# ScalarE log/exp path for the RMS-norm scale, activation-table awareness in the list scheduler, and the constant row load split in two

A Trainium2 kernel in Tile, reviewed for correctness before it was run.

## The reference

~~~python
import jax, jax.numpy as jnp
from jax import lax
import numpy as np
D_MODEL = 1024
BATCH = 1
SEQ = 256
DEPTH = 2
HEAD_DIM = 64
NSA_HEADS = 8
NSA_KV_GROUPS = 2
NSA_HPG = NSA_HEADS // NSA_KV_GROUPS
MOBA_HEADS = 8
CMP_STRIDE = 16
CMP_LEN = 2 * CMP_STRIDE
CMP_HIDDEN = 128
SEL_BLOCK = 64
SEL_TOPK = 16
WINDOW = 512
MOBA_BLOCK = 256
MOBA_TOPK = 3
Q_CHUNK = 128
ROPE_THETA = 10000.0
D_FF = -(-8 * D_MODEL // (3 * 256)) * 256
NEG = -1e30
FORCE_SCORE = 1e4
NSA_QW = NSA_HEADS * HEAD_DIM
NSA_KVW = NSA_KV_GROUPS * HEAD_DIM
NSA_GATEW = NSA_HEADS * 3
MOBA_W = MOBA_HEADS * HEAD_DIM
BRANCH_GATEW = 2 * D_MODEL
IN_SPLITS = (NSA_QW, NSA_KVW, NSA_KVW, NSA_KVW, NSA_KVW, NSA_KVW, NSA_KVW, NSA_GATEW, MOBA_W, MOBA_W, MOBA_W, BRANCH_GATEW)
IN_COLS = NSA_QW + 6 * NSA_KVW + NSA_GATEW + 3 * MOBA_W + BRANCH_GATEW
kernel_name = "nsa_moba_gated_hybrid_trunk"
def rms_norm(x, g, eps=1e-6):
    x32 = x.astype(jnp.float32)
    y = x32 * lax.rsqrt(jnp.mean(x32 * x32, axis=-1, keepdims=True) + eps)
    return y.astype(x.dtype) * g
def rope_angles(pos):
    inv = 1.0 / (ROPE_THETA ** (jnp.arange(0, HEAD_DIM, 2, dtype=jnp.float32) / HEAD_DIM))
    ang = pos.astype(jnp.float32)[..., None] * inv
    return jnp.cos(ang), jnp.sin(ang)
def apply_rope(x, cos, sin):
    cos = cos.astype(x.dtype)
    sin = sin.astype(x.dtype)
    x1, x2 = jnp.split(x, 2, axis=-1)
    return jnp.concatenate([x1 * cos - x2 * sin, x2 * cos + x1 * sin], axis=-1)
def masked_softmax(s, mask):
    s = jnp.where(mask, s.astype(jnp.float32), NEG)
    return jnp.where(mask, jax.nn.softmax(s, axis=-1), 0.0)
def _heads(t, n):
    b, s, _ = t.shape
    return t.reshape(b, s, n, HEAD_DIM).transpose(0, 2, 1, 3)
def nsa_mixer(q, k_cmp, v_cmp, k_slc, v_slc, k_win, v_win, gate_logits, positions, cos, sin,
              q_gain, k_gain, cmp_pe, ck_w1, ck_w2, cv_w1, cv_w2):
    B, S, _ = q.shape
    G, HPG, DH = NSA_KV_GROUPS, NSA_HPG, HEAD_DIM
    scale = DH ** -0.5
    cs, sn = cos[:, None], sin[:, None]
    q = apply_rope(rms_norm(_heads(q, NSA_HEADS), q_gain), cs, sn).reshape(B, G, HPG, S, DH)
    k_slc = apply_rope(rms_norm(_heads(k_slc, G), k_gain), cs, sn)
    k_win = apply_rope(rms_norm(_heads(k_win, G), k_gain), cs, sn)
    v_slc = _heads(v_slc, G)
    v_win = _heads(v_win, G)
    n_cmp = S // CMP_STRIDE - 1
    def blocks(t):
        tc = t.reshape(B, G, S // CMP_STRIDE, CMP_STRIDE, DH)
        blk = jnp.concatenate([tc[:, :, :-1], tc[:, :, 1:]], axis=3) + cmp_pe
        return blk.reshape(B, G, n_cmp, CMP_LEN * DH)
    k_c = jax.nn.gelu(blocks(_heads(k_cmp, G)) @ ck_w1) @ ck_w2
    v_c = jax.nn.gelu(blocks(_heads(v_cmp, G)) @ cv_w1) @ cv_w2
    cmp_start = jnp.arange(n_cmp) * CMP_STRIDE
    cmp_end = cmp_start + CMP_LEN - 1
    cos_c, sin_c = rope_angles(positions[:, cmp_end])
    k_c = apply_rope(rms_norm(k_c, k_gain), cos_c[:, None], sin_c[:, None])
    n_sb = S // SEL_BLOCK
    n_pick = min(SEL_TOPK, n_sb)
    sel_start = jnp.arange(n_sb) * SEL_BLOCK
    overlap = ((cmp_start[:, None] < sel_start[None, :] + SEL_BLOCK) &
               (cmp_start[:, None] + CMP_LEN > sel_start[None, :])).astype(jnp.float32)
    k_sb = k_slc.reshape(B, G, n_sb, SEL_BLOCK, DH)
    v_sb = v_slc.reshape(B, G, n_sb, SEL_BLOCK, DH)
    k_wp = jnp.pad(k_win, ((0, 0), (0, 0), (WINDOW, 0), (0, 0)))
    v_wp = jnp.pad(v_win, ((0, 0), (0, 0), (WINDOW, 0), (0, 0)))
    gates = jax.nn.sigmoid(gate_logits).reshape(B, S, G, HPG, 3).transpose(0, 2, 3, 1, 4)
    bi = jnp.arange(B)[:, None, None, None]
    gi = jnp.arange(G)[None, :, None, None]
    blk_id = jnp.arange(n_sb)
    def chunk(ci):
        s0 = ci * Q_CHUNK
        t = s0 + jnp.arange(Q_CHUNK)
        qc = lax.dynamic_slice_in_dim(q, s0, Q_CHUNK, axis=3)
        s_c = jnp.einsum('bghqd,bgnd->bghqn', qc, k_c) * scale
        p_c = masked_softmax(s_c, cmp_end[None, :] <= t[:, None])
        o_c = jnp.einsum('bghqn,bgnd->bghqd', p_c.astype(v_c.dtype), v_c)
        imp = jnp.einsum('bghqn,nj->bgqj', p_c, overlap)
        forced = (blk_id[None, :] == 0) | (blk_id[None, :] == (t // SEL_BLOCK)[:, None])
        imp = jnp.where(forced, FORCE_SCORE, imp)
        imp = jnp.where(sel_start[None, :] <= t[:, None], imp, NEG)
        _, idx = lax.top_k(imp, n_pick)
        kg = k_sb[bi, gi, idx]
        vg = v_sb[bi, gi, idx].reshape(B, G, Q_CHUNK, n_pick * SEL_BLOCK, DH)
        tok = idx[..., None] * SEL_BLOCK + jnp.arange(SEL_BLOCK)
        m_s = (tok <= t[:, None, None]).reshape(B, G, 1, Q_CHUNK, n_pick * SEL_BLOCK)
        s_s = jnp.einsum('bghqd,bgqnkd->bghqnk', qc, kg).reshape(B, G, HPG, Q_CHUNK, n_pick * SEL_BLOCK) * scale
        p_s = masked_softmax(s_s, m_s)
        o_s = jnp.einsum('bghqm,bgqmd->bghqd', p_s.astype(vg.dtype), vg)
        kw = lax.dynamic_slice_in_dim(k_wp, s0, Q_CHUNK + WINDOW, axis=2)
        vw = lax.dynamic_slice_in_dim(v_wp, s0, Q_CHUNK + WINDOW, axis=2)
        kpos = s0 - WINDOW + jnp.arange(Q_CHUNK + WINDOW)
        m_w = (kpos[None, :] <= t[:, None]) & (kpos[None, :] > t[:, None] - WINDOW) & (kpos[None, :] >= 0)
        s_w = jnp.einsum('bghqd,bgkd->bghqk', qc, kw) * scale
        p_w = masked_softmax(s_w, m_w)
        o_w = jnp.einsum('bghqk,bgkd->bghqd', p_w.astype(vw.dtype), vw)
        gc = lax.dynamic_slice_in_dim(gates, s0, Q_CHUNK, axis=3)
        return gc[..., 0:1] * o_c + gc[..., 1:2] * o_s + gc[..., 2:3] * o_w
    out = lax.map(chunk, jnp.arange(S // Q_CHUNK))
    return out.transpose(1, 0, 4, 2, 3, 5).reshape(B, S, NSA_HEADS * DH)
def moba_mixer(q, k, v, cos, sin, q_gain, k_gain):
    B, S, _ = q.shape
    H, DH, MB = MOBA_HEADS, HEAD_DIM, MOBA_BLOCK
    scale = DH ** -0.5
    cs, sn = cos[:, None], sin[:, None]
    q = apply_rope(rms_norm(_heads(q, H), q_gain), cs, sn)
    k = apply_rope(rms_norm(_heads(k, H), k_gain), cs, sn)
    v = _heads(v, H)
    n_blk = -(-S // MB)
    pad = n_blk * MB - S
    k_p = jnp.pad(k, ((0, 0), (0, 0), (0, pad), (0, 0)))
    v_p = jnp.pad(v, ((0, 0), (0, 0), (0, pad), (0, 0)))
    k_blk = k_p.reshape(B, H, n_blk, MB, DH)
    v_blk = v_p.reshape(B, H, n_blk, MB, DH)
    k_mean = jnp.mean(k_blk.astype(jnp.float32), axis=3).astype(k.dtype)
    n_pick = min(MOBA_TOPK, n_blk)
    bi = jnp.arange(B)[:, None, None, None]
    hi = jnp.arange(H)[None, :, None, None]
    blk_id = jnp.arange(n_blk)
    def chunk(ci):
        s0 = ci * Q_CHUNK
        t = s0 + jnp.arange(Q_CHUNK)
        own = s0 // MB
        qc = lax.dynamic_slice_in_dim(q, s0, Q_CHUNK, axis=2)
        gate = jnp.einsum('bhqd,bhnd->bhqn', qc, k_mean).astype(jnp.float32)
        _, idx = lax.top_k(jnp.where(blk_id < own, gate, NEG), n_pick)
        m_sel = jnp.repeat(idx < own, MB, axis=-1)
        kg = k_blk[bi, hi, idx]
        vg = v_blk[bi, hi, idx].reshape(B, H, Q_CHUNK, n_pick * MB, DH)
        s_sel = jnp.einsum('bhqd,bhqnkd->bhqnk', qc, kg).reshape(B, H, Q_CHUNK, n_pick * MB) * scale
        ko = lax.dynamic_slice_in_dim(k_p, own * MB, MB, axis=2)
        vo = lax.dynamic_slice_in_dim(v_p, own * MB, MB, axis=2)
        s_own = jnp.einsum('bhqd,bhkd->bhqk', qc, ko) * scale
        m_own = jnp.broadcast_to((own * MB + jnp.arange(MB))[None, :] <= t[:, None], s_own.shape)
        p = masked_softmax(jnp.concatenate([s_sel, s_own], axis=-1),
                           jnp.concatenate([m_sel, m_own], axis=-1)).astype(v.dtype)
        return (jnp.einsum('bhqm,bhqmd->bhqd', p[..., :n_pick * MB], vg) +
                jnp.einsum('bhqk,bhkd->bhqd', p[..., n_pick * MB:], vo))
    out = lax.map(chunk, jnp.arange(S // Q_CHUNK))
    return out.transpose(1, 0, 3, 2, 4).reshape(B, S, H * DH)
def setup_inputs(seed: int = 0) -> dict:
    key = jax.random.key(seed)
    ks = jax.random.split(key, 24)
    def nrm(k, shape, s):
        return jax.random.normal(k, shape, jnp.float32) * s
    L, D, DH = DEPTH, D_MODEL, HEAD_DIM
    positions = (jnp.arange(SEQ, dtype=jnp.int32)[None, :] +
                 jax.random.randint(ks[2], (BATCH, 1), 0, 1024, dtype=jnp.int32)).astype(jnp.int32)
    return {
        "x": nrm(ks[0], (BATCH, SEQ, D), 1.0),
        "c": nrm(ks[1], (BATCH, D), 1.0),
        "positions": positions,
        "w_ada": nrm(ks[3], (L, D, 6 * D), 0.5 * D ** -0.5),
        "b_ada": nrm(ks[4], (L, 6 * D), 0.02),
        "norm_mix": 1.0 + nrm(ks[5], (L, D), 0.02),
        "norm_ffn": 1.0 + nrm(ks[6], (L, D), 0.02),
        "w_in": nrm(ks[7], (L, D, IN_COLS), D ** -0.5),
        "nsa_q_gain": 1.0 + nrm(ks[8], (L, DH), 0.02),
        "nsa_k_gain": 1.0 + nrm(ks[9], (L, DH), 0.02),
        "nsa_cmp_pe": nrm(ks[10], (L, CMP_LEN, DH), 0.1),
        "nsa_cmp_k_w1": nrm(ks[11], (L, CMP_LEN * DH, CMP_HIDDEN), (CMP_LEN * DH) ** -0.5),
        "nsa_cmp_k_w2": nrm(ks[12], (L, CMP_HIDDEN, DH), CMP_HIDDEN ** -0.5),
        "nsa_cmp_v_w1": nrm(ks[13], (L, CMP_LEN * DH, CMP_HIDDEN), (CMP_LEN * DH) ** -0.5),
        "nsa_cmp_v_w2": nrm(ks[14], (L, CMP_HIDDEN, DH), CMP_HIDDEN ** -0.5),
        "moba_q_gain": 1.0 + nrm(ks[15], (L, DH), 0.02),
        "moba_k_gain": 1.0 + nrm(ks[16], (L, DH), 0.02),
        "w_up_nsa": nrm(ks[17], (L, NSA_QW, D), NSA_QW ** -0.5),
        "w_up_moba": nrm(ks[18], (L, MOBA_W, D), MOBA_W ** -0.5),
        "w_out": nrm(ks[19], (L, D, D), D ** -0.5),
        "w_ffn_in": nrm(ks[20], (L, D, 2 * D_FF), D ** -0.5),
        "w_ffn_out": nrm(ks[21], (L, D_FF, D), D_FF ** -0.5),
    }
def reference(x, c, positions, w_ada, b_ada, norm_mix, norm_ffn, w_in,
              nsa_q_gain, nsa_k_gain, nsa_cmp_pe, nsa_cmp_k_w1, nsa_cmp_k_w2,
              nsa_cmp_v_w1, nsa_cmp_v_w2, moba_q_gain, moba_k_gain,
              w_up_nsa, w_up_moba, w_out, w_ffn_in, w_ffn_out):
    cos, sin = rope_angles(positions)
    split_at = np.cumsum(IN_SPLITS)[:-1].tolist()
    for l in range(DEPTH):
        ada = jax.nn.silu(c) @ w_ada[l] + b_ada[l]
        sh_m, sc_m, g_m, sh_f, sc_f, g_f = jnp.split(ada[:, None, :], 6, axis=-1)
        h = rms_norm(x, norm_mix[l]) * (1.0 + sc_m) + sh_m
        (q_a, kc_a, vc_a, ks_a, vs_a, kw_a, vw_a, g_a,
         q_b, k_b, v_b, g_br) = jnp.split(h @ w_in[l], split_at, axis=-1)
        y_a = nsa_mixer(q_a, kc_a, vc_a, ks_a, vs_a, kw_a, vw_a, g_a, positions, cos, sin,
                        nsa_q_gain[l], nsa_k_gain[l], nsa_cmp_pe[l], nsa_cmp_k_w1[l],
                        nsa_cmp_k_w2[l], nsa_cmp_v_w1[l], nsa_cmp_v_w2[l])
        y_b = moba_mixer(q_b, k_b, v_b, cos, sin, moba_q_gain[l], moba_k_gain[l])
        gate_a, gate_b = jnp.split(jax.nn.sigmoid(g_br), 2, axis=-1)
        merged = gate_a * (y_a @ w_up_nsa[l]) + gate_b * (y_b @ w_up_moba[l])
        x = x + g_m * (merged @ w_out[l])
        h = rms_norm(x, norm_ffn[l]) * (1.0 + sc_f) + sh_f
        gt, up = jnp.split(h @ w_ffn_in[l], 2, axis=-1)
        x = x + g_f * ((jax.nn.silu(gt) * up) @ w_ffn_out[l])
    return x
_drawn_inputs = setup_inputs
def setup_inputs(seed=0):
    import zlib
    import numpy as np
    out = dict(_drawn_inputs(seed))
    spreads = {}
    factors = {'norm_mix': 8.0,
     'norm_ffn': 6.443,
     'nsa_q_gain': 8.0,
     'nsa_k_gain': 8.0,
     'nsa_cmp_pe': 8.0,
     'moba_q_gain': 8.0,
     'moba_k_gain': 8.0}
    for name, (base, spread) in spreads.items():
        noise = np.random.default_rng([zlib.crc32(name.encode()), seed]).standard_normal(out[name].shape)
        drawn = base * np.exp(spread * noise) if base else spread * noise
        out[name] = __import__('jax').numpy.asarray(drawn.astype(out[name].dtype))
    for name, factor in factors.items():
        out[name] = (out[name] * factor).astype(out[name].dtype)
    return out
~~~

## The kernel before

This version passed the check below.

Parts that the change does not touch are left out, as marked.

~~~python
from collections import deque
import concourse.bass as bass
import concourse.tile as tile
from concourse import mybir
from concourse.masks import make_identity
F32 = mybir.dt.float32
F32R = mybir.dt.float32r
BF16 = mybir.dt.bfloat16
I32 = mybir.dt.int32
AF = mybir.ActivationFunctionType
ALU = mybir.AluOpType
AX = mybir.AxisListType
PSUM = bass.MemoryType.PSUM
P = 128
NEG = -1e30
EPS = 1e-6
INV_FREQ = [
    1.0, 0.7498942017555237, 0.5623413324356079, 0.4216965138912201, 0.3162277638912201,
    0.23713736236095428, 0.17782793939113617, 0.1333521455526352, 0.10000000149011612,
    0.07498941570520401, 0.05623412877321243, 0.04216964915394783, 0.03162277862429619,
    0.0237137358635664, 0.017782794311642647, 0.01333521492779255, 0.009999999776482582,
    0.007498942315578461, 0.005623413249850273, 0.0042169648222625256, 0.003162277862429619,
# ... lines 23 to 26 left out
TWO_PI = 6.283185307179586
# ... lines 28 to 40 left out
class Val:
    def __init__(self, kind, view, name, dt):
        self.kind, self.view, self.slot, self.name, self.dt = kind, view, kind.slots[0], name, dt
        self.hist, self.ops, self.left, self.end, self.placed = [], 0, 0, 0.0, False
# ... lines 45 to 53 left out
class Ref:
# ... lines 55 to 69 left out
    def of(self, part):
        return self if part is None else Ref(self.val, self.fn, (self.part or ()) + (part,))
def AP(x):
    return x.ap() if isinstance(x, Ref) else x
def cols(x):
    n = 1
    for d in AP(x).shape[1:]:
        n *= d
    return n
class Op:
    def __init__(self, no, alts, key):
        self.no, self.alts, self.key = no, alts, key
        self.preds, self.succs, self.acc, self.new = {}, [], [], []
        self.bytes = 0
        self.level = 0.0
        self.stage, self.first, self.boost = None, False, 0.0
    def rank(self, e):
        return self.level + self.boost + (FIRST if self.first and e != "PE" else 0.0)
FIRST = 1000.0
LAT = {"PE": 0.24, "DVE": 0.09, "ACT": 0.09, "POOL": 0.2, "SP": 0.0, "Q": 0.0}
SIZE = {F32: 4, F32R: 4, BF16: 2, I32: 4}
class Program:
    WAIT = 1.0
    BIAS = {"DVE": 0.6, "POOL": 0.5}
    def __init__(self, nc):
        self.nc, self.ops, self.kinds, self.key, self.open, self.allvals = nc, [], {}, 0.0, None, []
        self.stage, self.first, self.boost = "", False, 0.0
    def slots(self, kind, aps, cells=None, psum=False):
        self.kinds[kind] = Kind([Slot(a, cells[i] if cells else [Cell()]) for i, a in enumerate(aps)], psum)
    def val(self, kind, view=lambda a: a, dt=None, spare=False):
        k = self.kinds[kind]
        v = Val(k, view, kind, dt)
        v.spare = spare
        k.queue.append(v)
        self.allvals.append(v)
        return Ref(v, lambda a: a)
    def touch(self, op, ref, write):
        if not isinstance(ref, Ref):
            return
        v, part = ref.val, ref.part or ()
        if v.ops == 0:
            assert write, "read before it is written"
            op.new.append(v)
        keep = []
        for h in v.hist:
            o, p, w = h
            n = min(len(p), len(part))
            if p[:n] == part[:n] and (w or write) and o is not op:
                op.preds[o.no] = o
            if not (write and p[:len(part)] == part):
                keep.append(h)
        keep.append((op, part, write))
        v.hist = keep
        if v not in op.acc:
            op.acc.append(v)
            v.ops += 1
    def ahead(self, on=True):
# ... lines 127 to 132 left out
        return Ahead()
    def op(self, alts, reads, writes, nbytes=0):
        if self.open is not None and list(alts) == ["PE"]:
            op = self.open
# ... lines 137 to 156 left out
    def levels(self):
# ... lines 158 to 161 left out
        for k in self.kinds.values():
            vs = list(k.queue)
            n = len(k.slots)
            for a, b in zip(vs, vs[n:]):
                if a.hist and b.hist:
                    last = max(h[0].no for h in a.hist)
                    first = b.first.no
                    if last < first:
                        soft.setdefault(last, []).append(self.ops[first])
        for op in reversed(self.ops):
            c = min(c for c, _ in op.alts.values()) + (op.bytes / 385e3 + 2.0 if op.bytes else 0.0)
            e = next(iter(op.alts))
            best = 0.0
            for s in op.succs:
                best = max(best, s.level + (0.0 if e in s.alts else LAT[e]))
            for s in soft.get(op.no, ()):
                best = max(best, s.level)
            op.level = best + c + op.key
    def order(self):
        for op in self.ops:
            for v in op.new:
                v.first = op
        for k in self.kinds.values():
            k.queue = deque(sorted((v for v in k.queue if v.ops), key=lambda v: v.first.no))
            for v in k.queue:
                v.left = v.ops
        self.levels()
        npred = {op.no: len(op.preds) for op in self.ops}
        rt = {op.no: {} for op in self.ops}
        free = {e: 0.0 for e in LAT}
        dma = 0.0
        ready = [op for op in self.ops if not npred[op.no]]
        out = []
        eps = {"PE": 0.08, "DVE": 0.05, "ACT": 0.05, "POOL": 0.05, "SP": 0.0, "Q": 0.0}
        ends = {}
        def place(op):
            t = 0.0
            taken = {}
            picks = []
            if any(not v.placed for v in op.acc if v not in op.new):
                return None
            for v in op.new:
                k = v.kind
                i = taken.get(id(k), 0)
                if len(k.queue) <= i or k.queue[i] is not v:
                    return None
                taken[id(k)] = i + 1
                best = None
                for s in k.slots:
                    if any(c.busy or id(c) in taken for c in s.cells) or (s.spare and not v.spare):
                        continue
                    f = max(c.free_at for c in s.cells)
                    if best is None or f < best[0]:
                        best = (f, s)
                    if k.inturn:
                        break
                if best is None:
                    return None
                for c in best[1].cells:
                    taken[id(c)] = 1
                t = max(t, best[0])
                picks.append(best[1])
            return t, picks
        loads = deque(op.no for op in self.ops if "SP" in op.alts)
        issued = set()
        while len(out) < len(self.ops):
# ... lines 228 to 231 left out
            for op in ready:
                if "SP" in op.alts and op.no != loads[0] and self.ops[loads[0]].stage == "lead":
                    continue
                pl = place(op)
                if pl is None:
                    continue
                for e, (c, _) in op.alts.items():
                    est = max(free[e], pl[0],
                              max((f if q == e else f + LAT[q] for f, q in rt[op.no].values()), default=0.0))
                    per.setdefault(e, []).append((est, op, pl[1], c))
            self.done, self.ready = out, ready
            assert per, "stuck"
            for e, cs in per.items():
                t0 = min(c[0] for c in cs)
                if e == "SP":
                    pick = min(cs, key=lambda c: (max(c[0], free[e] + 0.3), c[1].no))
                else:
                    pick = max((c for c in cs if c[0] <= t0 + eps[e]), key=lambda c: (c[1].rank(e), -c[1].no))
                    if pick[3] > 1.0 and e != "PE":
                        soon = [c for c in cs if c[0] < t0 + self.WAIT * pick[3]
                                and c[1].rank(e) > pick[1].rank(e) + 5.0]
                        if soon:
                            pick = min(soon, key=lambda c: (c[0], -c[1].rank(e)))
                if best is None or pick[0] < best[0]:
                    best = (pick[0], e, pick[1], pick[2], pick[3])
            t, e, op, picks, c = best
            if len(op.alts) > 1:
                done = {x: next(y[0] for y in per[x] if y[1] is op) + op.alts[x][0] for x in op.alts}
                e = min(done, key=lambda x: done[x] + self.BIAS.get(x, 0.0))
                c = op.alts[e][0]
                t = done[e] - c
            for v, s in zip(op.new, picks):
                v.kind.queue.popleft()
                v.slot, v.placed = s, True
                for cell in s.cells:
                    cell.busy = True
            if op.bytes:
                free[e] = t + c
                if e == "SP":
                    dma = max(dma, t + c + 0.5) + op.bytes / 385e3
                    end = dma + 2.0
                else:
                    end = t + c + 6.5
            else:
                free[e] = t + c
                end = t + c
            ends[op.no] = end
            for v in op.acc:
                v.left -= 1
                v.end = max(v.end, end + LAT[e])
                if v.left == 0:
                    for cell in v.slot.cells:
# ... lines 284 to 287 left out
            for s in op.succs:
                npred[s.no] -= 1
                rt[s.no][op.no] = (end, e if not op.bytes else "SP")
                if not npred[s.no]:
                    ready.append(s)
            out.append((t, e, op))
        self.rt, self.ends = rt, ends
        self.span = max(ends.values())
        self.trace = [(t, e, op, op.alts[e][0]) for t, e, op in out]
        return out
# ... lines 298 to 303 left out
class Engines:
    def __init__(self, prog):
        self.p, self.nc = prog, prog.nc
    def raw(self, eng, cost, fn, reads, writes):
        self.p.op({eng: (cost, [fn])}, reads, writes)
    @staticmethod
    def _psum(*rs):
        return any(isinstance(r, Ref) and r.val.kind.psum for r in rs)
    def _vec(self, engs, n, two, fn, reads, writes, psum=False, extra=0.0):
        alts = {}
        for e in engs:
# ... lines 315 to 317 left out
            else:
                alts[e] = (0.3 + n * (2.7e-3 if two else 2.0e-3) + extra, [lambda: fn(self.nc.gpsimd)])
        self.p.op(alts, reads, writes)
    def tt(self, out, a, b, op, engs=("DVE",)):
        self._vec(engs, cols(out), True, lambda v: v.tensor_tensor(AP(out), AP(a), AP(b), op=op), [a, b], [out])
    def stt(self, out, a, s, b, op0, op1, accum=None):
        kw = {} if accum is None else {"accum_out": accum}
        n = cols(out)
        self._vec(("DVE",), n, True,
                  lambda v: v.scalar_tensor_tensor(AP(out), AP(a), AP(s), AP(b), op0=op0, op1=op1,
                                                   **{k: AP(x) for k, x in kw.items()}),
                  [a, s, b], [out] + list(kw.values()), extra=0.08 if kw else 0.0)
    def ttr(self, out, a, b, op0, op1, init, accum):
        self._vec(("DVE",), cols(out), True,
                  lambda v: v.tensor_tensor_reduce(AP(out), AP(a), AP(b), 1.0, init, op0, op1, AP(accum)),
                  [a, b], [out, accum], extra=0.08)
    def ts(self, out, a, s1, s2, op0, op1=None, engs=("DVE",)):
        kw = {} if op1 is None else {"op1": op1}
        self._vec(engs, cols(out), False,
                  lambda v: v.tensor_scalar(AP(out), AP(a), AP(s1), AP(s2), op0=op0, **kw),
                  [a, s1, s2], [out], psum=self._psum(a))
    def copy(self, out, a, engs=("DVE",)):
        self._vec(engs, cols(out), False, lambda v: v.tensor_copy(AP(out), AP(a)), [a], [out], psum=self._psum(a))
    def reduce(self, out, a, op, negate=False):
        kw = {"negate": True} if negate else {}
        self._vec(("DVE",), cols(a), True, lambda v: v.tensor_reduce(AP(out), AP(a), op=op, axis=AX.X, **kw),
                  [a], [out])
    def recip(self, out, a):
        self._vec(("DVE",), cols(out), True, lambda v: v.reciprocal(AP(out), AP(a)), [a], [out])
    def act(self, out, a, func, scale=None, bias=None, accum=None):
        kw, reads = {}, [a]
        c = (0.17 if self._psum(a) else 0.215) + cols(out) / 1200
        if scale is not None:
            kw["scale"] = scale
            reads.append(scale)
            c += 0.08 if isinstance(scale, Ref) else 0.0
        if bias is not None:
            kw["bias"] = bias
            reads.append(bias)
            c += 0.08
        writes = [out]
        if accum is not None:
            kw["accum_out"] = accum
            writes.append(accum)
            c += 0.2
        self.p.op({"ACT": (c, [lambda: self.nc.scalar.activation(AP(out), AP(a), func,
                                                                 **{k: AP(x) for k, x in kw.items()})])},
                  reads, writes)
    def evac(self, out, a):
        n = cols(out)
        self.p.op({"ACT": (0.17 + n / 1200, [lambda: self.nc.scalar.activation(AP(out), AP(a), AF.Copy)]),
                   "DVE": (0.155 + n / 960, [lambda: self.nc.vector.tensor_copy(AP(out), AP(a))])}, [a], [out])
    def mm(self, out, lhsT, rhs, start, stop, cost=None):
        if cost is None:
            n = cols(rhs)
            full = str(AP(lhsT).dtype) == str(F32)
            cost = (4 * n / 2400 + 0.006) if full else n / 2400 + 0.0135
        self.p.op({"PE": (cost, [lambda: self.nc.tensor.matmul(AP(out), AP(lhsT), AP(rhs), start=start, stop=stop)])},
                  [lhsT, rhs], [out])
    def tr(self, out, a, ident):
        self.p.op({"PE": (0.109, [lambda: self.nc.tensor.transpose(AP(out), AP(a), AP(ident))])}, [a, ident], [out])
    def dma(self, out, src, q="SP"):
        o = AP(out)
        n = SIZE[o.dtype]
        for d in o.shape:
            n *= d
        eng = {"SP": self.nc.sync, "POOL": self.nc.gpsimd}[q]
        self.p.op({q: (0.07 if q == "SP" else 0.6, [lambda: eng.dma_start(AP(out), AP(src))])},
                  [src], [out], nbytes=max(n, 60000))
WHOLE = (0, 2, 4, 6)
WHOLE_UNITS = {(0, c, 1) for c in (2328, 2840, 3352)}
ADA_PACE = [(0.4, 2.5, 1.0), (0.4, 1.2, 0.6)]
LEAD_KEY = 3.0
HBOOST = (20.0, 20.0)
HALF_BOOST = 20.0
BOOST = {"nsa": (40.0, 30.0), "moba": (10.0, 0.0)}
OUT_TURNS = [(0, 0, 0), (1, 0, 0), (0, 0, 1), (0, 1, 0), (1, 1, 0), (1, 0, 1), (0, 1, 1), (1, 1, 1)]
FFN_TURNS = [(c, k, t) for t in range(2) for c, k in ((0, 0), (1, 0), (0, 1), (1, 1))]
def trunk_kernel(tc, pools, A):
    nc = tc.nc
    cp, ps, dr = pools
    L = A["w_in"].shape[0]
    D = A["x"].shape[-1]
    S = A["x"].shape[-2]
    DH = 64
    NT = S // P
    KD = D // P
    DFF = A["w_ffn_out"].shape[1]
    KF = DFF // P
    x_in = A["x"].rearrange("b s d -> (b s) d")
    out = A["out"].rearrange("b s d -> (b s) d")
    R = Program(nc)
    E_ = Engines(R)
    tt, stt, ttr, ts, act, evac, mm, tr, dma = (E_.tt, E_.stt, E_.ttr, E_.ts, E_.act, E_.evac, E_.mm, E_.tr, E_.dma)
    def tiles(kind, n, shape, dt=F32):
        R.slots(kind, [cp.tile(list(shape), dt, name=f"{kind}{i}", tag=f"{kind}{i}") for i in range(n)])
    def const(name, shape, dt=F32):
        tiles(name, 1, shape, dt)
        return R.val(name)
    banks = [ps.tile([P, 512], F32, name=f"bank{i}", tag=f"bank{i}") for i in range(8)]
# ... lines 418 to 420 left out
    NB = 17
    big = [Cell() for _ in range(NB)]
    first = cp.tile([P, 2048], F32, name="big0_", tag="big0")
    def arena(kind, ids, spare=(), inturn=False):
        def fresh(i):
            return lambda dt: cp.tile([P, 2048], dt, name=f"{kind}{i}", tag=f"big{i}")
# ... lines 427 to 447 left out
    def temp(n=512):
        return R.val("tmp", lambda a: a[:, :n])
    def small(n, tag, bufs=4):
        if tag not in R.kinds:
            tiles(tag, bufs, [P, n])
        return R.val(tag)
    def v3(t, b):
        return t.rearrange("p (a b) -> p a b", b=b)
    ident = const("ident", [P, P])
    identb = const("identb", [P, P], BF16)
    sel = const("sel", [P, 60])
    ones = const("ones", [1, P])
    mhalf = const("mhalf", [P, 1])
    crow = const("crow", [P, D])
    x = [const(f"x{t}", [P, D]) for t in range(NT)]
    NV = 2 * L * KD + L * 6 * KD + L * 16
    vecs = const("vecs", [P, NV + 35 + 256 * L])
    posi = vecs.of("pos")[:, NV:NV + 3].bitcast(I32)
    inv = vecs.of("inv")[:, NV + 3:NV + 35]
    gvec = [vecs.of("g")[:, NV + 35 + 256 * l:NV + 35 + 256 * (l + 1)] for l in range(L)]
    normT = vecs.of("norm")[:, :2 * L * KD].rearrange("p (a l k) -> p a l k", a=2, l=L)
    bT = vecs.of("b")[:, 2 * L * KD:8 * L * KD].rearrange("p (l s k) -> p l s k", l=L, s=6)
    peT = vecs.of("pe")[:, 8 * L * KD:NV].rearrange("p (l j) -> p l j", l=L)
    sincos = const("sincos", [P, 2, 3, 32])
    nsin = const("nsin", [P, 3, 2, 32])
    maskf = const("maskf", [P, 2 * P])
    zb = const("zb", [P, P], BF16)
    maskc = const("maskc", [P, NT, 256], BF16)
    rowv = const("rowv", [P, 1])
    hk = const("hk", [P, 64])
    hv = const("hv", [P, 128])
    kbd_tok = const("kbd_tok", [64, 128])
    vbd = [const(f"vbd{u}", [P, 128]) for u in range(2)]
    kbd = const("kbd", [P, 64])
    def pool_memset(v, val, eng="POOL"):
        e = {"POOL": nc.gpsimd, "DVE": nc.vector}[eng]
        E_.raw(eng, 0.2, lambda: e.memset(AP(v), val), [], [v])
    ada, mods = {}, {}
    def ada_tiles(l):
        if l not in ada:
            r, mod = {}, {}
            for nm, kind in (("m", 0), ("f", 3)):
                v = const(f"mod_{nm}{l}", [P, 2, KD])
                mod[kind] = v
                r["sh_" + nm] = v[:, 0]
# ... lines 493 to 495 left out
    def ada_dot(w, col):
        stt(w, w, 0.5, crow, ALU.mult, ALU.mult, accum=col)
    def ada_mod(l, k0, ks, part=None):
        v = mods[l][k0].of(part)
# ... lines 500 to 546 left out
    PACE = [0.0]
    class Unit:
        whole = None
    def split_unit(raw, kt, n, spare=False):
        w = kt * n
        u = Unit()
# ... lines 553 to 561 left out
    def load_unit(src, kt, n, whole=False, spare=False):
# ... lines 563 to 565 left out
        if whole:
            u = Unit()
            u.whole, u.kt, u.n = raw[:, :kt * n].rearrange("p (k n) -> p k n", k=kt), kt, n
            return u
        return split_unit(raw, kt, n, spare)
    def mm3(o, xs, wh, wl, first, last):
        xh, xl = xs[:2]
        with R.burst():
            mm(o, xh, wh, first, False)
            mm(o, xh, wl, False, False)
            mm(o, xl, wh, False, last)
    def part(o, xs, u, k0, first, last):
        for k in range(u.kt):
            if u.whole is not None:
                mm(o[:, :u.n], xs[k0 + k][2], u.whole[:, k], first and k == 0, last and k == u.kt - 1)
                continue
            mm3(o[:, :u.n], xs[k0 + k], u.hi[:, k], u.lo[:, k], first and k == 0, last and k == u.kt - 1)
    def split_into(hi, lo, src, scale=None):
        if scale is None:
            act(hi, src, AF.Copy)
            tt(lo, src, hi.bitcast(F32), ALU.subtract)
        else:
            act(hi, src, AF.Copy, scale=scale)
            stt(lo, src, scale, hi.bitcast(F32), ALU.mult, ALU.subtract)
        return [(hi[:, j * P:(j + 1) * P], lo[:, j * P:(j + 1) * P]) for j in range(4)]
    def quarter(v, i, *path):
        for p_ in path:
            v = v.of(p_)
        return v[:, i * 512:(i + 1) * 512]
    def rstd_of(ss, n, mul, add, tag):
        r = small(n, tag)
        ts(r, ss, mul, add, ALU.mult, ALU.add)
        mh = mhalf.to_broadcast([P, n])
        E_.raw("POOL", 1.1 + 0.13 * n, lambda: nc.gpsimd.tensor_tensor(AP(r), AP(r), AP(mh), op=ALU.pow), [r, mhalf], [r])
        return r
    def h_rstd(t):
        xr = [temp(), temp()]
        s2 = small(2, "ssx2")
        ss = small(1, "ssx")
        for i in range(2):
            xi, si, xo = x[t].of(i)[:, i * 512:(i + 1) * 512], s2.of(i)[:, i:i + 1], xr[i]
            R.op({"ACT": (0.84, [(lambda o, a, b: lambda: nc.scalar.activation(AP(o), AP(a), AF.Square, accum_out=AP(b)))
                                 (xo, xi, si)]),
                  "DVE": (0.77, [(lambda o, a, b: lambda: nc.vector.scalar_tensor_tensor(
                      AP(o), AP(a), 1.0, AP(a), op0=ALU.mult, op1=ALU.mult, accum_out=AP(b)))(xo, xi, si)])},
                 [xi], [xo, si])
        tt(ss, s2[:, 0:1], s2[:, 1:2], ALU.add)
        return xr, rstd_of(ss, 1, 1.0 / D, EPS, "rx")
    def h_norm(t):
        xr, r = h_rstd(t)
        for i in range(2):
            xi, xo = x[t].of(i)[:, i * 512:(i + 1) * 512], xr[i]
            R.op({"ACT": (0.72, [(lambda o, a: lambda: nc.scalar.activation(AP(o), AP(a), AF.Copy, scale=AP(r)))(xo, xi)]),
                  "DVE": (0.45, [(lambda o, a: lambda: nc.vector.tensor_scalar(AP(o), AP(a), AP(r), None, op0=ALU.mult))
                                 (xo, xi)])}, [xi, r], [xo])
        return xr
    def trans4(src):
        b = R.val("t")
        with R.burst():
            for k in range(4):
                tr(b[:, k * P:(k + 1) * P], src[:, k * P:(k + 1) * P], ident)
        return b
    def h_chain(t, Am, SHm):
        with R.ahead():
            R.boost = HBOOST[t]
            r = h_chain_(t, Am, SHm)
            R.boost = 0.0
            return r
    def h_chain_(t, Am, SHm):
        R.stage = R.stage[:1] + "h"
        xr = h_norm(t)
        res = []
        hv_ = R.val("hp", dt=F32R)
        for half in range(2):
            R.boost = HBOOST[t] + (0.0 if half else HALF_BOOST)
            b = trans4(xr[half])
            h = temp()
            hi, lo = quarter(hv_, 2 * half, half, 0), quarter(hv_, 2 * half + 1, half, 1)
            if half == 0 and t == 0:
                for k in range(4):
                    R.boost = HBOOST[t] + HALF_BOOST * (1 - k / 4)
                    cs_ = slice(k * P, (k + 1) * P)
                    d, u, v, i = (a.of(k)[:, cs_] for a in (h, hi, lo, b))
# ... lines 649 to 662 left out
    CT, ST = {}, {}
# ... lines 664 to 666 left out
    def rope_tables(l, gt):
        G = gt.rearrange("p (a d) -> p a d", d=DH)
        for t in range(3):
# ... lines 670 to 679 left out
            CT[t], ST[t] = ct, st
    def rope(src, nh, ci, t, rows=P):
        s3 = src.rearrange("p (h d) -> p h d", d=DH)
        s4 = src.rearrange("p (h two d) -> p h two d", two=2, d=32)
# ... lines 684 to 721 left out
    def angles():
# ... lines 723 to 727 left out
        po = ("POOL",)
        tt(a3, posf[:, :, None].to_broadcast([P, 3, 32]), inv[:, None, :].to_broadcast([P, 3, 32]), ALU.mult, engs=po)
        MAGIC = 12582912.0
        ts(kk, ang, 1.0 / TWO_PI, 0.0, ALU.mult, ALU.add, engs=po)
        ts(kk, kk, MAGIC, 0.0, ALU.add, ALU.add, engs=po)
        ts(kk, kk, -MAGIC, 0.0, ALU.add, ALU.add, engs=po)
        for c in (C1, C2, C3, C4):
            ts(kt, kk, -c, 0.0, ALU.mult, ALU.add, engs=po)
            tt(ang, ang, kt, ALU.add, engs=po)
        PIF = 3.1415925
        ts(ang, ang, PIF, -PIF, ALU.min, ALU.max, engs=po)
        act(sincos[:, 1].rearrange("p a b -> p (a b)"), ang, AF.Sin)
        act(ang, ang, AF.Abs)
        ts(ang, ang, -1.0, TWO_PI / 4, ALU.mult, ALU.add, engs=po)
        act(sincos[:, 0].rearrange("p a b -> p (a b)"), ang, AF.Sin)
        ts(nsin[:, :, 0, :], sincos[:, 1], -1.0, 0.0, ALU.mult, ALU.add, engs=po)
        E_.copy(nsin[:, :, 1, :], sincos[:, 1], engs=po)
    COLS = [(512, 512), (1024, 280), (0, 512), (1304, 512)]
    NC0 = 1816
    def lead_in(bs, h, W):
        R.stage = "lead"
        cr = R.val("aw")[0:1]
        dma(cr, A["c"])
        for t in range(NT):
            dma(x[t], x_in[t * P:(t + 1) * P])
        adas, raws = {}, {}
        def load(k):
            adas[k] = R.val("sa")
            src = A["w_ada"][0, :2 * D].rearrange("(j k p) c -> p j k c", j=2, p=P)[:, :, k]
            dma(adas[k].rearrange("p (j c) -> p j c", j=2), src)
            raws[k] = R.val("raw", lambda a: a[:, :NC0])
            dma(raws[k], W[k * P:(k + 1) * P, :NC0])
        load(0)
        dma(vecs, A["vecs"])
        for k in range(1, KD):
            load(k)
        with R.ahead():
            consts()
        R.first = True
        for i in range(2):
            th = temp()
            ci = cr[:, i * 512:(i + 1) * 512]
            act(th[0:1], ci, AF.Tanh, scale=0.5)
            stt(th[0:1], th[0:1], 1.0, ci, ALU.add, ALU.mult)
            b = R.val("acc")
            mm(b, ones, th[0:1], True, True)
            act(crow.of(i)[:, i * 512:(i + 1) * 512], b, AF.Copy)
        for kind in (1, 4):
            ts(bT[:, :, kind], bT[:, :, kind], 1.0, None, ALU.add)
        xr = [h_norm(t) for t in range(NT)]
        xT = {}
        for q in range(4):
            b = R.val("s" if q < 2 else "t")
            with R.burst():
                for k in range(2):
                    for t in range(NT):
                        c0 = (q % 2) * 256 + k * P
                        tr(b[:, (k * NT + t) * P:(k * NT + t + 1) * P], xr[t][q // 2][:, c0:c0 + P], ident)
            xT[q] = R.val("pt" if q < 3 else "tmp")
            evac(xT[q], b)
        R.first = False
        R.key = 4.0
        angles()
        rope_tables(0, gvec[0])
        R.key = 0.0
        mod = ada_tiles(0)[0][0]
# ... lines 794 to 796 left out
        ds, hiv, lov = R.val("hd"), R.val("hp", dt=F32R), R.val("hp", dt=F32R)
        for k in range(KD):
            if k == 2:
                masks()
            R.key = LEAD_KEY * (KD - k)
            for j in range(2):
                ada_dot(adas[k][:, j * D:(j + 1) * D], mod.of(k)[:, j, k:k + 1])
            with R.ahead():
                ada_mod(0, 0, slice(k, k + 1), part=k)
                d, hi, lo = (a.of(k)[:, k * 256:(k + 1) * 256] for a in (ds, hiv, lov))
                act(d, xT[k // 2][:, (k % 2) * 256:(k % 2 + 1) * 256], AF.Identity,
                    scale=mod.of(k)[:, 1, k:k + 1], bias=mod.of(k)[:, 0, k:k + 1])
                act(hi, d, AF.Copy)
                tt(lo, d, hi.bitcast(F32), ALU.subtract)
# ... lines 811 to 823 left out
    def sublayer_mix(l, h):
        W = A["w_in"][l]
# ... lines 826 to 829 left out
        E = [quarter(ev, i, i) for i in range(2)]
# ... lines 831 to 1177 left out
        for c in range(2):
# ... lines 1179 to 1185 left out
            for t in range(NT):
                m1, m2 = temp(), temp()
                stt(m1, tg[(c, t)], 1.0, bs[("w_up_nsa", t)], ALU.add, ALU.mult)
                stt(m2, tg[(2 + c, t)], 1.0, bs[("w_up_moba", t)], ALU.add, ALU.mult)
                tt(m1, m1, m2, ALU.add, engs=("DVE", "POOL"))
                mT[t] += split_into(quarter(mv[t], 2 * c, c, 0), quarter(mv[t], 2 * c + 1, c, 1), trans4(m1), 0.5)
        WO = A["w_out"][l]
        R.stage = f"{l}wout"
        gate(l, "g_m")
        hf = [None, None]
        us = {}
        bs = {(c, t): R.val("n") for t in range(NT) for c in range(2)}
        for kh in range(2):
            for c in range(2):
                us[(c, kh)] = load_unit(WO[kh * 512:(kh + 1) * 512, c * 512:(c + 1) * 512], 4, 512, spare=True)
        for c, kh, t in OUT_TURNS:
            part(bs[(c, t)], mT[t], us[(c, kh)], 4 * kh, kh == 0, kh == 1)
        for t in range(NT):
            for c in range(2):
                resid(l, t, c, bs[(c, t)], ada[l]["g_m"])
            hf[t] = h_chain(t, ada[l]["A_f"], ada[l]["sh_f"])
        return hf
    def resid(l, t, c, b, g):
        cs_ = slice(c * 512, (c + 1) * 512)
        r = temp()
        R.boost = HBOOST[t] if l < L - 1 or g is ada[l]["g_m"] else 0.0
        with R.ahead():
            tt(r, b, g[:, cs_], ALU.mult)
            xx = x[t].of(c)[:, cs_]
            tt(xx, xx, r, ALU.add)
        R.boost = 0.0
    def sublayer_ffn(l, h):
        W = A["w_ffn_in"][l]
        R.stage = f"{l}ffn"
        aT = {t: [] for t in range(NT)}
        last = [None]
        def post(t, n, bg, bu):
            th = temp(n)
# ... lines 1224 to 1229 left out
            if t == 0:
                last[0] = R.val("aT", dt=F32R)
            hi, lo = (quarter(last[0], 2 * t + i, t, i)[:, :n] for i in range(2))
            act(hi, bt[:, :n], AF.Copy)
            tt(lo, bt[:, :n], hi.bitcast(F32), ALU.subtract)
# ... lines 1235 to 1257 left out
        WO = A["w_ffn_out"][l]
# ... lines 1259 to 1263 left out
        for i in range(nu):
            ada_pace(PACE[0])
            raw = R.val("raw")
            dma(raw.rearrange("p (k n) -> p k n", k=2), WO[i * 256:(i + 1) * 256].rearrange("(k p) n -> p k n", p=P))
            us.append(split_unit(raw, 2, D, l < L - 1 and i >= nu - 4))
        nl = 3 if l == L - 1 else 4
        keys = [(i, t, k, c) for i in range(nu - nl) for t in range(NT) for k in range(2) for c in range(2)]
        if l == L - 1:
            keys += [(i, t, k, c) for t in range(NT) for c in range(2) for i in range(nu - nl, nu) for k in range(2)]
        else:
            keys += [(i, t, k, c) for t in range(NT) for i in range(nu - nl, nu) for k in range(2) for c in range(2)]
        for i, t, k, c in keys:
            kk = 2 * i + k
            cs_ = slice(c * 512, (c + 1) * 512)
            mm3(bs[(t, c)], aT[t][kk], us[i].hi[:, k, cs_], us[i].lo[:, k, cs_], kk == 0, kk == KF - 1)
        hn = []
        for t in range(NT):
            for c in range(2):
                resid(l, t, c, bs[(t, c)], ada[l]["g_f"])
                if l == L - 1:
                    dma(out[t * P:(t + 1) * P, c * 512:(c + 1) * 512], x[t].of(c)[:, c * 512:(c + 1) * 512])
            if l < L - 1:
                hn.append(h_chain(t, ada[l + 1]["A_m"], ada[l + 1]["sh_m"]))
        return hn
    h = [[], []]
    for l in range(L):
        h = sublayer_mix(l, h)
        h = sublayer_ffn(l, h)
    with tc.manual_schedule():
        R.emit()
    return R
_INS = ["x", "c", "w_in",
        "nsa_cmp_k_w1", "nsa_cmp_k_w2", "nsa_cmp_v_w1", "nsa_cmp_v_w2",
        "w_up_moba", "w_out", "w_ffn_in", "w_ffn_out"]
def kernel(**inputs):
    import numpy as np
    import concourse.bacc as bacc
    from concourse.bass_utils import run_bass_kernel_spmd
    nc = bacc.Bacc("TRN2", target_bir_lowering=False, num_devices=1)
    host = {name: np.asarray(inputs[name]) for name in _INS}
    L, D = inputs["norm_mix"].shape
    def turned(a):
        return np.asarray(a).reshape(-1, P).T
    host["w_ada"] = np.asarray(inputs["w_ada"]).transpose(0, 2, 1)
    wn = np.asarray(inputs["w_up_nsa"])
    host["w_up_nsa"] = wn.reshape(L, 2, 4, 64, D).transpose(0, 2, 1, 3, 4).reshape(L, 512, D)
    host["vecs"] = np.concatenate([turned(inputs[n]) for n in ("norm_mix", "norm_ffn", "b_ada", "nsa_cmp_pe")], axis=1)
    pos = np.asarray(inputs["positions"]).reshape(-1)
    spots = np.zeros((P, 3), pos.dtype)
    spots[:, :2] = pos.reshape(2, P).T
    for g in range(2):
        spots[g * 32:g * 32 + 15, 2] = pos[31::16]
    gains = np.concatenate([np.asarray(inputs[n]) for n in
                            ("nsa_q_gain", "nsa_k_gain", "moba_q_gain", "moba_k_gain")], axis=1)
    rows = np.concatenate([np.array(INV_FREQ, np.float32), gains.reshape(-1)])
    host["vecs"] = np.concatenate([host["vecs"], spots.view(np.float32), np.repeat(rows[None], P, axis=0)], axis=1)
    arrays, aps = {}, {}
    for name, a in host.items():
        a = np.ascontiguousarray(a)
        arrays["in_" + name] = a
        aps[name] = nc.dram_tensor("in_" + name, a.shape, mybir.dt.from_np(a.dtype), kind="ExternalInput").ap()
    shape = tuple(inputs["x"].shape)
    aps["out"] = nc.dram_tensor("out_0", shape, F32, kind="ExternalOutput").ap()
    with tile.TileContext(nc) as tc:
        with tc.tile_pool(name="cp", bufs=1) as cp, tc.tile_pool(name="ps", bufs=1, space=PSUM) as ps, \
                tc.tile_pool(name="dr", bufs=1, space=bass.MemoryType.DRAM) as dr:
            trunk_kernel(tc, (cp, ps, dr), aps)
    r = run_bass_kernel_spmd(nc, [arrays], core_ids=[0])
    return r.results[0]["out_0"]
~~~

## The change

The change shortens the RMS-norm chain between sublayers. It computes the reciprocal root as exp(-0.5·ln(mean+eps)) on ScalarE, folds the first half's sum into the bias, and preloads the table set that holds both functions while ScalarE would otherwise wait. The list scheduler now charges a table switch when it orders ScalarE work, and its bias against DVE is retuned. The broadcast rows (inverse frequencies and gains) leave `vecs` for a DMA of their own, so the small per-partition vectors arrive before the first weights.

~~~diff
--- before.py
+++ after.py
@@ -82,16 +82,18 @@
         self.preds, self.succs, self.acc, self.new = {}, [], [], []
         self.bytes = 0
         self.level = 0.0
         self.stage, self.first, self.boost = None, False, 0.0
+        self.func, self.loads = None, None
     def rank(self, e):
         return self.level + self.boost + (FIRST if self.first and e != "PE" else 0.0)
 FIRST = 1000.0
 LAT = {"PE": 0.24, "DVE": 0.09, "ACT": 0.09, "POOL": 0.2, "SP": 0.0, "Q": 0.0}
+TABLES = ((AF.Exp, AF.Tanh), (AF.Sin,), (AF.Silu, AF.Sin, AF.Tanh), (AF.Ln, AF.Exp))
 SIZE = {F32: 4, F32R: 4, BF16: 2, I32: 4}
 class Program:
     WAIT = 1.0
-    BIAS = {"DVE": 0.6, "POOL": 0.5}
+    BIAS = {"DVE": 0.8, "POOL": 0.5}
     def __init__(self, nc):
         self.nc, self.ops, self.kinds, self.key, self.open, self.allvals = nc, [], {}, 0.0, None, []
         self.stage, self.first, self.boost = "", False, 0.0
     def slots(self, kind, aps, cells=None, psum=False):
@@ -193,8 +195,9 @@
         ready = [op for op in self.ops if not npred[op.no]]
         out = []
         eps = {"PE": 0.08, "DVE": 0.05, "ACT": 0.05, "POOL": 0.05, "SP": 0.0, "Q": 0.0}
         ends = {}
+        table = ()
         def place(op):
             t = 0.0
             taken = {}
             picks = []
@@ -264,8 +267,13 @@
                 v.kind.queue.popleft()
                 v.slot, v.placed = s, True
                 for cell in s.cells:
                     cell.busy = True
+            if op.loads is not None:
+                table = op.loads
+            if e == "ACT" and op.func is not None and op.func not in table:
+                table = next(x for x in TABLES if op.func in x)
+                t = max(t, free[e] + 1.28)
             if op.bytes:
                 free[e] = t + c
                 if e == "SP":
                     dma = max(dma, t + c + 0.5) + op.bytes / 385e3
@@ -343,9 +351,9 @@
         self._vec(("DVE",), cols(a), True, lambda v: v.tensor_reduce(AP(out), AP(a), op=op, axis=AX.X, **kw),
                   [a], [out])
     def recip(self, out, a):
         self._vec(("DVE",), cols(out), True, lambda v: v.reciprocal(AP(out), AP(a)), [a], [out])
-    def act(self, out, a, func, scale=None, bias=None, accum=None):
+    def act(self, out, a, func, scale=None, bias=None, accum=None, late=()):
         kw, reads = {}, [a]
         c = (0.17 if self._psum(a) else 0.215) + cols(out) / 1200
         if scale is not None:
             kw["scale"] = scale
@@ -359,11 +367,13 @@
         if accum is not None:
             kw["accum_out"] = accum
             writes.append(accum)
             c += 0.2
-        self.p.op({"ACT": (c, [lambda: self.nc.scalar.activation(AP(out), AP(a), func,
-                                                                 **{k: AP(x) for k, x in kw.items()})])},
-                  reads, writes)
+        op = self.p.op({"ACT": (c, [lambda: self.nc.scalar.activation(AP(out), AP(a), func,
+                                                                      **{k: AP(x) for k, x in kw.items()})])},
+                       reads + list(late), writes)
+        if any(func in x for x in TABLES):
+            op.func = func
     def evac(self, out, a):
         n = cols(out)
         self.p.op({"ACT": (0.17 + n / 1200, [lambda: self.nc.scalar.activation(AP(out), AP(a), AF.Copy)]),
                    "DVE": (0.155 + n / 960, [lambda: self.nc.vector.tensor_copy(AP(out), AP(a))])}, [a], [out])
@@ -460,12 +470,13 @@
     mhalf = const("mhalf", [P, 1])
     crow = const("crow", [P, D])
     x = [const(f"x{t}", [P, D]) for t in range(NT)]
     NV = 2 * L * KD + L * 6 * KD + L * 16
-    vecs = const("vecs", [P, NV + 35 + 256 * L])
+    vecs = const("vecs", [P, NV + 3])
+    rows = const("rows", [P, 32 + 256 * L])
     posi = vecs.of("pos")[:, NV:NV + 3].bitcast(I32)
-    inv = vecs.of("inv")[:, NV + 3:NV + 35]
-    gvec = [vecs.of("g")[:, NV + 35 + 256 * l:NV + 35 + 256 * (l + 1)] for l in range(L)]
+    inv = rows.of("inv")[:, :32]
+    gvec = [rows.of("g")[:, 32 + 256 * l:32 + 256 * (l + 1)] for l in range(L)]
     normT = vecs.of("norm")[:, :2 * L * KD].rearrange("p (a l k) -> p a l k", a=2, l=L)
     bT = vecs.of("b")[:, 2 * L * KD:8 * L * KD].rearrange("p (l s k) -> p l s k", l=L, s=6)
     peT = vecs.of("pe")[:, 8 * L * KD:NV].rearrange("p (l j) -> p l j", l=L)
     sincos = const("sincos", [P, 2, 3, 32])
@@ -597,23 +608,36 @@
         ts(r, ss, mul, add, ALU.mult, ALU.add)
         mh = mhalf.to_broadcast([P, n])
         E_.raw("POOL", 1.1 + 0.13 * n, lambda: nc.gpsimd.tensor_tensor(AP(r), AP(r), AP(mh), op=ALU.pow), [r, mhalf], [r])
         return r
-    def h_rstd(t):
+    def h_rstd(t, log):
         xr = [temp(), temp()]
         s2 = small(2, "ssx2")
-        ss = small(1, "ssx")
+        b, r = small(1, "ssx"), small(1, "rx")
         for i in range(2):
             xi, si, xo = x[t].of(i)[:, i * 512:(i + 1) * 512], s2.of(i)[:, i:i + 1], xr[i]
             R.op({"ACT": (0.84, [(lambda o, a, b: lambda: nc.scalar.activation(AP(o), AP(a), AF.Square, accum_out=AP(b)))
                                  (xo, xi, si)]),
                   "DVE": (0.77, [(lambda o, a, b: lambda: nc.vector.scalar_tensor_tensor(
                       AP(o), AP(a), 1.0, AP(a), op0=ALU.mult, op1=ALU.mult, accum_out=AP(b)))(xo, xi, si)])},
                  [xi], [xo, si])
-        tt(ss, s2[:, 0:1], s2[:, 1:2], ALU.add)
-        return xr, rstd_of(ss, 1, 1.0 / D, EPS, "rx")
-    def h_norm(t):
-        xr, r = h_rstd(t)
+            if i == 0:
+                ts(b, si, 1.0 / D, EPS, ALU.mult, ALU.add)
+        s1 = s2.of(1)[:, 1:2]
+        if log:
+            act(r, s1, AF.Ln, scale=1.0 / D, bias=b)
+            act(r, r, AF.Exp, scale=-0.5)
+        else:
+            ts(r, s1, 1.0 / D, b, ALU.mult, ALU.add)
+            E_.raw("POOL", 1.23, lambda: nc.gpsimd.tensor_tensor(AP(r), AP(r), AP(mhalf), op=ALU.pow), [r, mhalf], [r])
+        return xr, r
+    def log_soon(late):
+        R.boost = 1000.0
+        op = R.op({"ACT": (1.28, [lambda: nc.scalar.preload_act_table_set("natural_log_exp_and_others")])}, late, [])
+        op.loads = TABLES[3]
+        R.boost = 0.0
+    def h_norm(t, log=True):
+        xr, r = h_rstd(t, log)
         for i in range(2):
             xi, xo = x[t].of(i)[:, i * 512:(i + 1) * 512], xr[i]
             R.op({"ACT": (0.72, [(lambda o, a: lambda: nc.scalar.activation(AP(o), AP(a), AF.Copy, scale=AP(r)))(xo, xi)]),
                   "DVE": (0.45, [(lambda o, a: lambda: nc.vector.tensor_scalar(AP(o), AP(a), AP(r), None, op0=ALU.mult))
@@ -756,11 +780,13 @@
             src = A["w_ada"][0, :2 * D].rearrange("(j k p) c -> p j k c", j=2, p=P)[:, :, k]
             dma(adas[k].rearrange("p (j c) -> p j c", j=2), src)
             raws[k] = R.val("raw", lambda a: a[:, :NC0])
             dma(raws[k], W[k * P:(k + 1) * P, :NC0])
+        dma(vecs, A["vecs"])
         load(0)
-        dma(vecs, A["vecs"])
-        for k in range(1, KD):
+        load(1)
+        dma(rows, A["rows"])
+        for k in range(2, KD):
             load(k)
         with R.ahead():
             consts()
         R.first = True
@@ -773,9 +799,9 @@
             mm(b, ones, th[0:1], True, True)
             act(crow.of(i)[:, i * 512:(i + 1) * 512], b, AF.Copy)
         for kind in (1, 4):
             ts(bT[:, :, kind], bT[:, :, kind], 1.0, None, ALU.add)
-        xr = [h_norm(t) for t in range(NT)]
+        xr = [h_norm(t, False) for t in range(NT)]
         xT = {}
         for q in range(4):
             b = R.val("s" if q < 2 else "t")
             with R.burst():
@@ -1197,8 +1223,9 @@
         bs = {(c, t): R.val("n") for t in range(NT) for c in range(2)}
         for kh in range(2):
             for c in range(2):
                 us[(c, kh)] = load_unit(WO[kh * 512:(kh + 1) * 512, c * 512:(c + 1) * 512], 4, 512, spare=True)
+        log_soon([yv, *tgv.values()])
         for c, kh, t in OUT_TURNS:
             part(bs[(c, t)], mT[t], us[(c, kh)], 4 * kh, kh == 0, kh == 1)
         for t in range(NT):
             for c in range(2):
@@ -1276,8 +1303,10 @@
             kk = 2 * i + k
             cs_ = slice(c * 512, (c + 1) * 512)
             mm3(bs[(t, c)], aT[t][kk], us[i].hi[:, k, cs_], us[i].lo[:, k, cs_], kk == 0, kk == KF - 1)
         hn = []
+        if l < L - 1:
+            log_soon(last)
         for t in range(NT):
             for c in range(2):
                 resid(l, t, c, bs[(t, c)], ada[l]["g_f"])
                 if l == L - 1:
@@ -1315,9 +1344,10 @@
         spots[g * 32:g * 32 + 15, 2] = pos[31::16]
     gains = np.concatenate([np.asarray(inputs[n]) for n in
                             ("nsa_q_gain", "nsa_k_gain", "moba_q_gain", "moba_k_gain")], axis=1)
     rows = np.concatenate([np.array(INV_FREQ, np.float32), gains.reshape(-1)])
-    host["vecs"] = np.concatenate([host["vecs"], spots.view(np.float32), np.repeat(rows[None], P, axis=0)], axis=1)
+    host["vecs"] = np.concatenate([host["vecs"], spots.view(np.float32)], axis=1)
+    host["rows"] = np.repeat(rows[None], P, axis=0)
     arrays, aps = {}, {}
     for name, a in host.items():
         a = np.ascontiguousarray(a)
         arrays["in_" + name] = a
~~~

## The check

The check is the build for the chip, then a run in the instruction-level simulator with its race detector on. The run must end, and the outputs must be finite and agree with the reference within bounds. The ways it can end:

A. it passes
B. a data race: two accesses to the same memory (SBUF, PSUM or DRAM) that nothing orders, a PSUM bank conflict among them
C. a semaphore race: a wait that different increments can meet, or an increment or clear that is not ordered with a wait and can change what the wait sees
D. deadlock or hang: instructions wait on each other for ever, whether the build finds the cycle, the simulator stops, or the run times out
E. NaN or inf turns up in an output or on the way
F. wrong values: finite, but they differ from the reference by more than the check allows
G. a read of memory that was never written or still holds another tile's data, or an access out of bounds
H. the build refuses the kernel: no space, an operand or instruction that the hardware rules do not allow, or a check of the builder such as low-precision accumulation
I. the chip stops the program with an error

## The review, before the run

**Norm arithmetic.** For i=0, `ts(b, si, 1.0 / D, EPS, ALU.mult, ALU.add)` gives b = s0/D + eps. `act(r, s1, AF.Ln, scale=1.0 / D, bias=b)` then gives ln((s0+s1)/D + eps), and `act(r, r, AF.Exp, scale=-0.5)` gives the reciprocal root. The lead path computes s1/D + b and applies `ALU.pow` with `mhalf`, a [P,1] operand matching [P,1] data. Epsilon is added once. The Ln argument is positive, so no NaN can arise.

**Precision.** ln of a mean square of ordinary size is a few units at most, so fp32 rounding leaves about 1e-7 relative in r. By the Trainium skill's "ScalarE: Activation LUTs", chip exp can be off by up to 165 ULP, about 1e-5. Both top-k picks are degenerate (4 of 4 blocks; one MoBA block), so no discrete choice can flip. A common row scale largely cancels in the later q and k norms.

**Ordering of the small tiles.** The b op reads part 0 of `s2` and Ln reads part 1. `touch` adds both writers as predecessors, and `bias` is appended to `reads`. The in-place Exp is excluded from depending on itself by `o is not op`. `ssx` and `rx` keep their 4 slots. Emission follows predecessors, and Tile adds the waits from the real operands.

**Closures.** `r` and `mhalf` are bound per call. The inner lambda's `b` is a parameter and does not capture the new `b`.

**Preload op.** It has no outputs. Its reads of `yv`, `tgv` or `last[0]` add the values' writers as predecessors and extend their lifetimes. It takes no slot and waits only for ops already traced, so it cannot close a cycle of predecessors. `left` falls when it is placed, so cells are still freed. `last[0]` has been replaced by a written `aT` value by then.

**Table sets.** `TABLES[3]` is (Ln, Exp). The same skill page says `natural_log_exp_and_others` holds both, and that the back end puts a load before every activation that needs one. A misplaced preload therefore costs time, not values.

**Scheduler.** `table` and the extra 1.28 only delay `t` and `free["ACT"]`; successors receive the later `end`. A changed `BIAS["DVE"]` yields another order, but slot reuse is still gated by `busy` and the per-kind queue. A greedy order that trips `assert per, "stuck"` is possible in principle, though no new slot demand appears.

**Row split.** `vecs` is NV+3 = 163 columns, and the host concatenates 32+96+32 plus 3 `spots`. `rows` is 32 + 512 = 544 columns; the host repeats 32 + 2·256 values over P. At 32-byte padding, 672 + 2176 = 2848 bytes, which equals the old 707-column tile. `inv` and `gvec` are rebased to 0 and 32. `dma(rows, A["rows"])` is traced before `angles()` and `rope_tables`. In the in-order lead queue it sits behind `load(1)`, and the visible per-k work does not need `rows` to release a slot. `host["rows"]` becomes a DRAM input through the existing loop.

**PSUM and semaphores.** No bank assignment, accumulation flag or hand-written semaphore changes.

**Least trusted place.** `log_soon` and the new `act` tail rest on unseen lines: that `Program.op` returns its Op, that `yv` and `tgv` exist in `sublayer_mix`, that no other caller uses `h_rstd(t)`, and that the builder accepts `preload_act_table_set` under manual scheduling. `op = self.open` makes `open` an Op, which fits `op` returning one but does not prove it. Next comes the mixed immediate and pointer `ts(r, s1, 1.0 / D, b, ...)`, which the Trainium skill's "VectorE: DVE Perf Modes" supports: a scalar operand is either an immediate or a [P,1] operand.

Chances: A 0.79, B 0.02, C 0.01, D 0.03, E 0.01, F 0.04, G 0.02, H 0.07, I 0.01.

Forecast: A

## The result

The version passed the check. It also gave the right result on a Trainium2 chip.

## Which parts matter

Each of these was run through the same check:

- the change without its part at lines 93 to 268 (from `BIAS = {"DVE": 0.6, "POOL": 0.5}`) of the kernel before: passed the check
- the change without its part at lines 347 to 365 (from `def act(self, out, a, func, scale=None, bias=None, accum=None):`) of the kernel before: passed the check

## Why

**Norm scale.** For i = 0, `ts(b, si, 1.0 / D, EPS, ALU.mult, ALU.add)` gives s0/D + eps. `act(r, s1, AF.Ln, scale=1.0 / D, bias=b)` adds s1/D, and `act(r, r, AF.Exp, scale=-0.5)` gives the reciprocal root. Epsilon enters once and keeps the logarithm's argument positive. Taking `s2.of(0)[:, 0:1]` for `s1` would give a finite but wrong scale (not run).

**Order of the small tiles.** `touch` makes a conflict only where the part prefixes agree. The op on `b` therefore depends on the writer of part 0 of `s2`, and Ln depends on the writer of part 1. `bias` is appended to `reads`, and `ts` lists `[a, s1, s2]`, so both paths also depend on the writer of `b`. Leaving `b` out of that list could have emitted its reader before its writer (not run).

**Preload.** `log_soon` has no outputs and takes no slot. Its predecessors are the writers of `yv` and the `tgv` values, or of `last[0]`. All of them are traced earlier, so it closes no cycle of predecessors. It does hold those values' cells until it is placed, because `touch` counts it in `v.ops`; `v.left` falls at placement. Called when one of those values exists but has not had its first write, it would hit the assertion "read before it is written" (not run).

**The returned op.** `op.loads = TABLES[3]` needs `R.op` to return its Op. That line is left out above, but the build would have raised an error if nothing came back. `act` attaches `func` only when some table holds it, so `next(x for x in TABLES if op.func in x)` always finds one. `table` is assigned in `order` itself, not in the nested `place`, so it needs no `nonlocal`.

**Scheduler.** The table charge raises `t`, which can change the order, but `busy` and the kind queues still guard reuse. With the part from `BIAS` to the charge left out, the kernel passed. With the `act` part left out, `func` is never set, so the charge never fires; that passed too. Correctness therefore rests neither on the new bias nor on the table charge.

**`late` in `act`.** The kernel before had no such argument, and the diff adds no call that passes it, so it stays empty.

**Row split.** NV is 160, so `vecs` has 163 columns and `rows` has 32 + 2·256 = 544. The host arrays have the same widths. `inv` now starts at 0 and `gvec` at 32. Keeping the old NV + 35 base would have run layer 1's slice past column 544 (not run). `dma(rows, A["rows"])` is traced before `angles()` and `rope_tables`. In the in-order lead queue it waits behind `load(1)`, and the visible work per k does not read `rows`, so nothing shown lets it hold `load(1)` back.

**Numerics.** Four blocks with four picks, and one MoBA block, leave no discrete choice to flip, so a relative error near 1e-5 in the scale cannot change which blocks are used.

**Not settled.** Neither partial run removes the Ln/Exp path, the preload or the row split; the full version and both partial runs contain them, so no run isolates any of the three. No error margin is shown, so how much of the bound the Ln/Exp path uses is unknown. Whether the kernel got faster is not shown.

## On a chip

The Trainium skill's "ScalarE: Activation LUTs" leaves one matter that a simulator pass need not settle: a function missing from the active table set gives wrong values without a fault. The result states that this version was also right on a Trainium2 chip, which closes it for the inputs run. Whether the preload saves time there rests on nothing shown.

## The review in hindsight

The forecast of A was right. Two steps decided it: following `b`, `s1` and `r` through the read lists, and seeing that `log_soon` takes no slot and waits only for ops already traced. The 7 percent on H rested mostly on left-out lines, such as whether `Program.op` returns its Op; the build closed that.

Two small flaws remain. "A common row scale largely cancels in the later q and k norms" does not carry the numerics. The shift `sh_m` is added after the scale, and the feed-forward, value and gate paths have no such norm. The absence of a discrete choice and the size of the error were the better grounds, though with no margin shown it is the run that shows they sufficed. The new `late` argument was also never closed, although the diff shows that no call passes it.

"No new slot demand appears" is true of slot counts, but the preload holds `yv`, `tgv` and `last[0]` until it is placed. The review had noted the longer lifetimes two paragraphs earlier without joining the two.

## What to carry to other kernels

When a change adds an op to a list scheduler only for its side effect, check that its reads have been written, that its predecessors were all traced earlier, and which slots it keeps until it is placed. When a reciprocal root becomes exp(-0.5·ln), check that epsilon enters once, that every pointer operand is among the listed reads, and that one table set holds both functions. When a packed constant is split in two, recompute every column base and the host widths together.
